# A change to a kernel

A Trainium2 kernel in Tile. Each change is traced through the code before it is run; then its result is given, and at the end why.

## The inputs

From the reference program:

~~~python
D_MODEL = 1024
BATCH = 1
SEQ = 128
DEPTH = 2
DEC_BATCH = 1
DEC_SEQ = 512
PAST_LEN = 128
GRID_W = 64
SC_WIDTH = D_MODEL // 2
SC_KERNEL = 3
N_HEADS = 8
QK_DIM = 64
V_DIM = 2 * QK_DIM
ATTN_WIDTH = N_HEADS * V_DIM
CF_WIDTH = D_MODEL // 2
CF_KERNEL = 31
D_FF = 4 * D_MODEL
N_BRANCH = 3
Q_BLOCK = 128
ROPE_BASE = 10000.0
EPS = 1e-6
IN_SIZES = (SC_WIDTH, SC_WIDTH, SC_WIDTH,
            N_HEADS * 2 * QK_DIM, N_HEADS * 2 * QK_DIM, ATTN_WIDTH,
            2 * CF_WIDTH, D_MODEL, D_MODEL, D_MODEL)
IN_COLS = 3 * SC_WIDTH + 2 * N_HEADS * 2 * QK_DIM + ATTN_WIDTH + 2 * CF_WIDTH + N_BRANCH * D_MODEL
kernel_name = "hybrid_diff_flow_gated_branches_step"
_drawn_inputs = setup_inputs
def setup_inputs(seed: int = 0) -> dict:
    key = jax.random.key(seed)
    ks = jax.random.split(key, 40)
    def nrm(i, shape, scale):
        return jax.random.normal(ks[i], shape, jnp.float32) * scale
    def gain(i, shape):
        return 1.0 + 0.05 * jax.random.normal(ks[i], shape, jnp.float32)
    D, L = D_MODEL, DEPTH
    return {
        "x_prompt": nrm(0, (BATCH, SEQ, D), 1.0),
        "x_sample": nrm(1, (DEC_BATCH, DEC_SEQ, D), 1.0),
        "cache_k": nrm(2, (DEC_BATCH, L, PAST_LEN, N_HEADS, 2, QK_DIM), 1.0),
        "cache_v": nrm(3, (DEC_BATCH, L, PAST_LEN, N_HEADS, V_DIM), 1.0),
        "c": nrm(4, (DEC_BATCH, D), 1.0),
        "c_ctx": nrm(5, (D,), 1.0),
        "w_mod": nrm(6, (L, D, 6 * D), 0.5 * D ** -0.5),
        "b_mod": nrm(7, (L, 6 * D), 0.02),
        "g_pre_mix": gain(8, (L, D)),
        "g_post_mix": gain(9, (L, D)),
        "g_pre_mlp": gain(10, (L, D)),
        "g_post_mlp": gain(11, (L, D)),
        "w_in": nrm(12, (L, D, IN_COLS), D ** -0.5),
        "sc_conv_w": nrm(13, (L, SC_KERNEL, SC_WIDTH), SC_KERNEL ** -0.5),
        "sc_w_out": nrm(14, (L, SC_WIDTH, D), SC_WIDTH ** -0.5),
        "lam_q1": nrm(15, (L, QK_DIM), 0.1),
        "lam_k1": nrm(16, (L, QK_DIM), 0.1),
        "lam_q2": nrm(17, (L, QK_DIM), 0.1),
        "lam_k2": nrm(18, (L, QK_DIM), 0.1),
        "subln_g": gain(19, (L, V_DIM)),
        "attn_w_out": nrm(20, (L, ATTN_WIDTH, D), ATTN_WIDTH ** -0.5),
        "cf_conv_w": nrm(21, (L, CF_KERNEL, CF_WIDTH), CF_KERNEL ** -0.5),
        "cf_conv_b": nrm(22, (L, CF_WIDTH), 0.02),
        "cf_ln_g": gain(23, (L, CF_WIDTH)),
        "cf_ln_b": nrm(24, (L, CF_WIDTH), 0.02),
        "cf_w_out": nrm(25, (L, CF_WIDTH, D), CF_WIDTH ** -0.5),
        "cf_b_out": nrm(26, (L, D), 0.02),
        "w_o": nrm(27, (L, D, D), D ** -0.5),
        "w_ff1": nrm(28, (L, D, D_FF), D ** -0.5),
        "w_ff2": nrm(29, (L, D_FF, D), D_FF ** -0.5),
    }
def setup_inputs(seed=0):
    import zlib
    import numpy as np
    out = dict(_drawn_inputs(seed))
    spreads = {}
    factors = {'g_post_mlp': 3.016,
     'lam_q1': 7.766,
     'lam_k1': 8.0,
     'lam_q2': 26.003,
     'lam_k2': 6.938,
     'subln_g': 24.623,
     'cf_conv_b': 8.0,
     'cf_ln_g': 27.529,
     'cf_ln_b': 64.0,
     'cf_b_out': 47.271,
     'g_post_mix': 2.789}
    for name, (base, spread) in spreads.items():
        noise = np.random.default_rng([zlib.crc32(name.encode()), seed]).standard_normal(out[name].shape)
        drawn = base * np.exp(spread * noise) if base else spread * noise
        out[name] = __import__('jax').numpy.asarray(drawn.astype(out[name].dtype))
    for name, factor in factors.items():
        out[name] = (out[name] * factor).astype(out[name].dtype)
    return out
~~~

## The kernel

This version passes the check below.

~~~python
import math
from contextlib import ExitStack
import numpy as np
import concourse.bass as bass
import concourse.tile as tile
from concourse import mybir
from concourse._compat import with_exitstack
from concourse.masks import make_identity
F32 = mybir.dt.float32
F32R = mybir.dt.float32r
AF = mybir.ActivationFunctionType
ALU = mybir.AluOpType
AX = mybir.AxisListType
P = 128
D = 1024
KD = D // P
DEPTH = 2
TC = 128
TL = 512
T = TC + TL
TH = T // 2
NH = 8
QK = 64
SCT = 4
CFT = 4
SC_K = 3
CF_K = 31
CHUNKS = (4, 8, 8, 8, 4)
GRID_W = 64
EPS = 1e-6
CH = 64
W_BG, W_CG, W_XI, W_Q, W_K, W_ZA, W_ZG, W_GA, W_GB, W_GC = 0, 4, 8, 12, 20, 28, 32, 36, 44, 52
NB_IN = 60
PARAMS = [
    ("g_pre_mix", KD), ("g_post_mix", KD), ("g_pre_mlp", KD), ("g_post_mlp", KD), ("b_mod", 6 * KD),
    ("sc_w", SCT * SC_K), ("cf_w", CFT * CF_K), ("cf_b", CFT), ("ln_g", CFT), ("ln_b", CFT),
    ("cf_b_out", KD), ("subln", 1), ("lam", 4 * QK),
]
OFF = {}
_o = 0
for _n, _s in PARAMS:
    OFF[_n] = (_o, _s)
    _o += _s
NPAR = _o
UW = 688
PAD = CF_K // 2
NU = 49
NW = 5
NRAW = 3
@with_exitstack
def trunk_kernel(ctx: ExitStack, tc: tile.TileContext, xT, crow, wmod, win, wv, wa, wc, wattn, wo, wff1, wff2,
                 par, ck, cv, rope, yT, nk, nv):
    nc = tc.nc
    cst = ctx.enter_context(tc.tile_pool(name="cst", bufs=1))
    lay = ctx.enter_context(tc.tile_pool(name="lay", bufs=2))
    wp = ctx.enter_context(tc.tile_pool(name="wp", bufs=1))
    up = ctx.enter_context(tc.tile_pool(name="up", bufs=1))
    sm = ctx.enter_context(tc.tile_pool(name="sm", bufs=1))
    psP = ctx.enter_context(tc.tile_pool(name="psP", bufs=3, space=bass.MemoryType.PSUM))
    psS = ctx.enter_context(tc.tile_pool(name="psS", bufs=2, space=bass.MemoryType.PSUM))
    dr = ctx.enter_context(tc.tile_pool(name="dr", bufs=1, space=bass.MemoryType.DRAM))
    uid = [0]
    def nm(s):
        uid[0] += 1
        return f"{s}_{uid[0]}"
    def U(dt=F32, w=T):
        return up.tile([P, UW], dt, tag="U", name=nm("u"), bufs=NU)[:, :w]
    def PP():
        return psP.tile([P, 2, 512], F32, tag="P", name=nm("pp"))
    def PS():
        return psS.tile([P, 512], F32, tag="S", name=nm("ps"))
    def f(ap):
        return ap.bitcast(F32)
    def two(ap):
        return ap.rearrange("p (a b) -> p a b", a=2)
    HALF = [(0, TH), (TH, T)]
    SEG = [[(0, TC, 0), (TC, TH, 1)], [(TH, T, 1)]]
    ident = cst.tile([P, P], F32, name="ident")
    make_identity(nc, ident)
    ones = cst.tile([P, P], F32, name="ones")
    nc.vector.memset(ones, 1.0)
    mhalf = cst.tile([P, 5], F32, name="mhalf")
    nc.vector.memset(mhalf, -0.5)
    rp = cst.tile([P, 2, TL], F32, name="rp")
    def raw_load(src):
        r = wp.tile([P, KD * P], F32, tag="raw", name=nm("raw"), bufs=NRAW)
        nc.sync.dma_start(r, src)
        return r
    def wblock(src, eng=None):
        r = raw_load(src)
        wh = wp.tile([P, KD * P], F32R, tag="wh", name=nm("wh"), bufs=NW)
        wl = wp.tile([P, KD * P], F32R, tag="wl", name=nm("wl"), bufs=NW)
        nc.scalar.copy(wh, r)
        (eng or nc.vector).tensor_sub(wl, r, f(wh))
        return wh, wl
    def gemm(outs, wb, rhs, ks, koff=0):
        wh, wl = wb
        n = len(ks)
        for i, k in enumerate(ks):
            hi, lo = rhs[k]
            s = slice((i + koff) * P, (i + koff + 1) * P)
            for o, a, b in outs:
                nc.tensor.matmul(o, wh[:, s], hi[:, a:b], start=(i == 0), stop=False)
            for o, a, b in outs:
                nc.tensor.matmul(o, wh[:, s], lo[:, a:b], start=False, stop=False)
            for o, a, b in outs:
                nc.tensor.matmul(o, wl[:, s], hi[:, a:b], start=False, stop=(i == n - 1))
    R8 = list(range(KD))
    R4 = R8[:4]
    def proj(wb, rhs, ks=R8, koff=0):
        pt = PP()
        gemm([(pt[:, i, :TH], *HALF[i]) for i in range(2)], wb, rhs, ks, koff)
        return pt[:, :, :TH]
    def proj_half(wb, rhs, hf, ks=R8, koff=0):
        pt = PS()
        gemm([(pt[:, :TH], *HALF[hf])], wb, rhs, ks, koff)
        return pt[:, :TH]
    def stat(s, c0, c1, inv_n, power, cuts=None, pos=None):
        n = c1 - c0
        ch = CH if n % P else P
        nch = n // ch
        ps = PS()
        for j in range(nch):
            o = c0 + j * ch
            o = o if pos is None else pos(o)
            nc.tensor.matmul(ps[:ch, j:j + 1], s[:, o:o + ch], ones[:, 0:1], start=True, stop=True)
        v = sm.tile([P, 5], F32, tag="st", name=nm("st"), bufs=4)[:ch, :nch]
        if power:
            nc.vector.tensor_scalar(v, ps[:ch, :nch], inv_n, EPS, op0=ALU.mult, op1=ALU.add)
            nc.gpsimd.tensor_tensor(v, v, mhalf[:ch, :nch], op=ALU.pow)
        else:
            nc.vector.tensor_scalar(v, ps[:ch, :nch], inv_n, None, op0=ALU.mult)
        dg = U()
        dv = dg[:ch, :n].rearrange("p (a b) -> p a b", b=ch)
        nc.vector.tensor_mul(dv, ident[:ch, None, :ch].to_broadcast([ch, nch, ch]),
                             v[:, :, None].to_broadcast([ch, nch, ch]))
        if n == TH:
            pb = PS()
            nc.tensor.matmul(pb[:, :TH], ones[:ch, :], dg[:ch, :TH], start=True, stop=True)
            return pb[:, :TH]
        pb = PP()
        cuts = cuts or HALF
        for i, (a, b) in enumerate(cuts):
            nc.tensor.matmul(pb[:, i, :b - a], ones[:ch, :], dg[:ch, a:b], start=True, stop=True)
        return pb if cuts is not HALF else pb[:, :, :TH]
    def sq_acc(acc, src, a, b, first):
        if first:
            nc.scalar.activation(acc[:, a:b], src, AF.Square)
        else:
            q = U()
            nc.scalar.activation(q[:, a:b], src, AF.Square)
            nc.gpsimd.tensor_add(acc[:, a:b], acc[:, a:b], q[:, a:b])
    def modulate(x, acc, G, B, h, hf):
        a, b = HALF[hf]
        pb = stat(acc, a, b, 1.0 / D, True)
        rs = U()
        nc.scalar.copy(rs[:, a:b], pb)
        for k in range(KD):
            t = U()
            for s, e, g in SEG[hf]:
                nc.vector.scalar_tensor_tensor(t[:, s:e], x[k][:, s:e], G[:, k, g:g + 1], rs[:, s:e],
                                               op0=ALU.mult, op1=ALU.mult)
                nc.scalar.activation(h[k][0][:, s:e], t[:, s:e], AF.Identity, bias=B[:, k, g:g + 1])
                nc.vector.scalar_tensor_tensor(h[k][1][:, s:e], t[:, s:e], B[:, k, g:g + 1], f(h[k][0])[:, s:e],
                                               op0=ALU.add, op1=ALU.subtract)
    def residual(xsrc, m, acc, E, hf, nacc):
        a, b = HALF[hf]
        xs = []
        for k in range(KD):
            xk = U()
            nc.sync.dma_start(xk[:, a:b], xsrc[k][:, a:b])
            xs.append(xk)
        pb = stat(acc, a, b, 1.0 / D, True)
        rs = U()
        nc.scalar.copy(rs[:, a:b], pb)
        for k in range(KD):
            for s, e, g in SEG[hf]:
                nc.vector.scalar_tensor_tensor(m[k][:, s:e], m[k][:, s:e], E[:, k, g:g + 1], rs[:, s:e],
                                               op0=ALU.mult, op1=ALU.mult)
            nc.vector.tensor_add(m[k][:, a:b], m[k][:, a:b], xs[k][:, a:b])
            if nacc is not None:
                sq_acc(nacc, m[k][:, a:b], a, b, k == 0)
    def hl():
        return U(F32R), U(F32R)
    def split(t, hi, lo, eng=None):
        nc.scalar.copy(hi, t)
        nc.vector.tensor_sub(lo, t, f(hi))
    def load_par(l):
        p = lay.tile([P, NPAR], F32, tag="par", name=nm("par"))
        nc.sync.dma_start(p, par[l])
        mod = lay.tile([P, 6 * KD, 2], F32, tag="mod", name=nm("mod"))
        der = lay.tile([P, 4, KD, 2], F32, tag="der", name=nm("der"))
        return p, mod, der
    def pr(p, name, shape=None):
        o, s = OFF[name]
        a = p[:, o:o + s]
        return a if shape is None else a.rearrange(shape[0], **shape[1])
    def cond():
        cb = [[U(w=D // 2) for _ in range(2)] for _ in range(2)]
        for g in range(2):
            for i in range(2):
                nc.sync.dma_start(cb[g][i], crow[:, g, i * D // 2:(i + 1) * D // 2])
                nc.scalar.activation(cb[g][i], cb[g][i], AF.Silu)
        return cb
    def modvec(l, st, j, cb):
        p, mod, der = st
        part = sm.tile([P, KD, 2, 2], F32, tag="part", name=nm("part"), bufs=2)
        for m in range(KD):
            r = raw_load(wmod[l, j * KD + m])
            for g in range(2):
                for i in range(2):
                    junk = U(w=D // 2)
                    nc.vector.tensor_tensor_reduce(out=junk, in0=r[:, i * D // 2:(i + 1) * D // 2], in1=cb[g][i],
                                                   op0=ALU.mult, op1=ALU.add, scale=1.0, scalar=0.0,
                                                   accum_out=part[:, m, g, i:i + 1])
        sl = mod[:, j * KD:(j + 1) * KD, :]
        o = OFF["b_mod"][0] + j * KD
        nc.vector.tensor_add(sl, part[:, :, :, 0], p[:, o:o + KD, None].to_broadcast([P, KD, 2]))
        nc.vector.tensor_add(sl, sl, part[:, :, :, 1])
        which = {1: (0, "g_pre_mix"), 2: (1, "g_post_mix"), 4: (2, "g_pre_mlp"), 5: (3, "g_post_mlp")}.get(j)
        if which is not None:
            i, gn = which
            g = pr(p, gn)[:, :, None].to_broadcast([P, KD, 2])
            if j in (1, 4):
                nc.vector.scalar_tensor_tensor(der[:, i], sl, 1.0, g, op0=ALU.add, op1=ALU.mult)
            else:
                nc.vector.tensor_mul(der[:, i], sl, g)
    st = [None, None]
    st[0] = load_par(0)
    x = [U() for _ in range(KD)]
    acc = U()
    for k in range(KD):
        nc.sync.dma_start(x[k], xT[k])
        sq_acc(acc, x[k], 0, T, k == 0)
    cb = cond()
    modvec(0, st[0], 1, cb)
    modvec(0, st[0], 0, cb)
    nc.sync.dma_start(rp, rope)
    h = [hl() for _ in range(KD)]
    for hf in range(2):
        modulate(x, acc, st[0][2][:, 0], st[0][1][:, 0:KD], h, hf)
    xsrc = xT
    for l in range(DEPTH):
        p, mod, der = st[l]
        lam_init = 0.8 - 0.6 * math.exp(-0.3 * l)
        def mt(i):
            return wblock(win[l, i])
        cw = pr(p, "cf_w", ("p (a b) -> p a b", dict(b=CF_K)))
        def pads(g):
            nc.gpsimd.memset(g[:, 0:PAD], 0.0)
            nc.gpsimd.memset(g[:, PAD + TC:2 * PAD + TC], 0.0)
            nc.gpsimd.memset(g[:, 2 * PAD + T:3 * PAD + T], 0.0)
        def pos(t):
            return t if t < TC else t + PAD
        ZW = T + PAD
        def conv(g, j):
            z = U(w=ZW)
            nc.scalar.activation(z, g[:, PAD:PAD + ZW], AF.Identity, bias=pr(p, "cf_b")[:, j:j + 1],
                                 scale=cw[:, j, PAD:PAD + 1])
            cz.append(z)
            for k in range(CF_K):
                if k != PAD:
                    nc.vector.scalar_tensor_tensor(z, g[:, k:k + ZW], cw[:, j, k:k + 1], z, op0=ALU.mult, op1=ALU.add)
                    yield
        cz = []
        gt = []
        wbs = [mt(i) for j in range(2) for i in (W_ZG + j, W_ZA + j)]
        for j in range(2):
            gt.append(U(w=UW))
            pads(gt[j])
        for hf in range(2):
            for j in range(2):
                pg = proj_half(wbs[2 * j], h, hf)
                pa = proj_half(wbs[2 * j + 1], h, hf)
                a = HALF[hf][0]
                for s, e, _ in SEG[hf]:
                    o = gt[j][:, PAD + pos(s):PAD + pos(s) + e - s]
                    nc.scalar.activation(o, pg[:, s - a:e - a], AF.Sigmoid)
                    nc.vector.tensor_mul(o, pa[:, s - a:e - a], o)
        def cgate(j):
            gt.append(U(w=UW))
            pads(gt[j])
            pg = proj(mt(W_ZG + j), h)
            pa = proj(mt(W_ZA + j), h)
            for i in range(2):
                a = HALF[i][0]
                for s, e, _ in SEG[i]:
                    o = gt[j][:, PAD + pos(s):PAD + pos(s) + e - s]
                    nc.scalar.activation(o, pg[:, i, s - a:e - a], AF.Sigmoid)
                    nc.vector.tensor_mul(o, pa[:, i, s - a:e - a], o)
        def taps():
            for j in range(CFT):
                yield from conv(gt[j], j)
        tap = taps()
        lv = pr(p, "lam", ("p (a b) -> p a b", dict(a=4)))
        ls = sm.tile([P, 4], F32, tag="lam", name=nm("lam"), bufs=2)
        for i in range(2):
            nc.vector.tensor_tensor_reduce(out=U(w=QK), in0=lv[:, 2 * i], in1=lv[:, 2 * i + 1], op0=ALU.mult,
                                           op1=ALU.add, scale=1.0, scalar=0.0, accum_out=ls[:, i:i + 1])
        nc.scalar.activation(ls[:, 0:2], ls[:, 0:2], AF.Exp)
        nc.vector.tensor_sub(ls[:, 2:3], ls[:, 1:2], ls[:, 0:1])
        nc.vector.tensor_scalar(ls[:, 3:4], ls[:, 2:3], lam_init, None, op0=ALU.subtract)
        nlam = ls[:, 3:4]
        gsub = sm.tile([P, 1], F32, tag="gsub", name=nm("gsub"), bufs=2)
        nc.vector.tensor_scalar(gsub, pr(p, "subln"), 1.0 - lam_init, None, op0=ALU.mult)
        WENG = nc.gpsimd
        def v_pair(pi):
            wbs = [wblock(wv[l, 2 * pi + i], WENG) for i in range(2)]
            vt = [hl() for _ in range(2)]
            vc = [sm.tile([P, 2, P], F32R, tag="vc", name=nm("vc"), bufs=4) for _ in range(2)]
            vo = sm.tile([P, 2 * P], F32, tag="vo", name=nm("vo"), bufs=2)
            cvt = sm.tile([P, 2 * P], F32, tag="cvt", name=nm("cvt"), bufs=2)
            nc.sync.dma_start(cvt, cv[l, :, 2 * pi * P:(2 * pi + 2) * P])
            for i in range(2):
                split(cvt[:, i * P:(i + 1) * P], vt[i][0][:, 0:P], vt[i][1][:, 0:P])
            for t0 in range(0, 5, 2):
                tts = [t for t in (t0, t0 + 1) if t < 5]
                pt = PP()
                for ti, tt in enumerate(tts):
                    o = pt[:, ti, :2 * P]
                    for k in range(KD):
                        wh, wl = wbs[k // 4]
                        s = slice((k % 4) * 2 * P, (k % 4 + 1) * 2 * P)
                        ts = slice(tt * P, (tt + 1) * P)
                        nc.tensor.matmul(o, h[k][0][:, ts], wh[:, s], start=(k == 0), stop=False)
                        nc.tensor.matmul(o, h[k][0][:, ts], wl[:, s], start=False, stop=False)
                        nc.tensor.matmul(o, h[k][1][:, ts], wh[:, s], start=False, stop=(k == KD - 1))
                for ti, tt in enumerate(tts):
                    if tt == 0:
                        nc.scalar.copy(vo, pt[:, ti, :2 * P])
                        nc.sync.dma_start(nv[l, :, 2 * pi * P:(2 * pi + 2) * P], vo)
                        for i in range(2):
                            split(vo[:, i * P:(i + 1) * P], vc[i][:, 0], vc[i][:, 1])
                lt = [t for t in tts if t > 0]
                i0 = lt[0] - t0
                for i in range(2):
                    src = pt[:, i0:i0 + len(lt), i * P:(i + 1) * P]
                    ds = [vt[i][c][:, lt[0] * P:(lt[-1] + 1) * P].rearrange("p (a b) -> p a b", b=P) for c in range(2)]
                    nc.scalar.copy(ds[0], src)
                    nc.vector.tensor_sub(ds[1], src, f(ds[0]))
            return vt, vc
        def qk_head(hd, isk):
            pt = proj(wblock(win[l, (W_K if isk else W_Q) + hd], WENG), h)
            r = U()
            if isk:
                nc.scalar.copy(two(r), pt)
            else:
                nc.scalar.activation(two(r), pt, AF.Copy, scale=QK ** -0.5)
            sw = U(w=TL)
            for q4 in range(4):
                o = q4 * 32
                i = (q4 ^ 1) * 32
                nc.sync.dma_start(sw[o:o + 32, :], r[i:i + 32, TC:])
            nc.gpsimd.tensor_mul(sw, sw, rp[:, 1])
            t = U(w=TL)
            nc.gpsimd.tensor_mul(t, r[:, TC:], rp[:, 0])
            nc.vector.tensor_add(t, t, sw)
            hi, lo = hl()
            if not isk:
                split(t, hi[:, :TL], lo[:, :TL])
                split(r[:, :TC], hi[:, TL:], lo[:, TL:])
                return [(hi, lo)]
            split(t, hi[:, TC:], lo[:, TC:])
            ckt = sm.tile([P, P], F32, tag="ckt", name=nm("ckt"), bufs=2)
            nc.sync.dma_start(ckt, ck[l, hd])
            split(ckt, hi[:, :TC], lo[:, :TC])
            nc.sync.dma_start(nk[l, hd], r[:, :TC])
            kc = sm.tile([P, 2, P], F32R, tag="kc", name=nm("kc"), bufs=2)
            split(r[:, :TC], kc[:, 0], kc[:, 1])
            return [(hi, lo), kc]
        def softmax(S, n, view):
            mx = sm.tile([P, 2], F32, tag="mx", name=nm("mx"), bufs=4)
            su = sm.tile([P, 2], F32, tag="su", name=nm("su"), bufs=4)
            pp = [U() for _ in range(2)]
            for c in range(2):
                nc.vector.tensor_reduce(mx[:, c:c + 1], S[c], axis=AX.XY if view else AX.X, op=ALU.max, negate=True)
                o = pp[c][:, :n]
                nc.scalar.activation(two(o) if view else o, S[c], AF.Exp, bias=mx[:, c:c + 1],
                                     accum_out=su[:, c:c + 1])
            nc.vector.reciprocal(su, su)
            nc.vector.tensor_mul(su[:, 1:2], su[:, 1:2], nlam)
            nc.gpsimd.tensor_scalar(pp[1][:, :n], pp[1][:, :n], su[:, 1:2], None, op0=ALU.mult)
            nc.vector.scalar_tensor_tensor(pp[0][:, :n], pp[0][:, :n], su[:, 0:1], pp[1][:, :n],
                                           op0=ALU.mult, op1=ALU.add)
            return pp[0]
        def three(out, A, B, start, stop):
            nc.tensor.matmul(out, A[0], B[0], start=start, stop=False)
            nc.tensor.matmul(out, A[0], B[1], start=False, stop=False)
            nc.tensor.matmul(out, A[1], B[0], start=False, stop=stop)
        def scores(qp, kp, qt):
            S = []
            qs = slice(qt * P, (qt + 1) * P)
            for c in range(2):
                pt = PP()
                r = slice(c * QK, (c + 1) * QK)
                for i in range(2):
                    ks = slice(i * TH, (i + 1) * TH)
                    three(pt[:, i, :TH], (qp[0][r, qs], qp[1][r, qs]), (kp[0][r, ks], kp[1][r, ks]), True, True)
                S.append(pt[:, :, :TH])
            return softmax(S, T, True)
        def ctx_scores(qp, kc):
            pt = PP()
            qs = slice(TL, T)
            for c in range(2):
                r = slice(c * QK, (c + 1) * QK)
                three(pt[:, c, :TC], (qp[0][r, qs], qp[1][r, qs]), (kc[r, 0], kc[r, 1]), True, True)
            return softmax([pt[:, c, :TC] for c in range(2)], TC, False)
        def values(aa, ac, v, vc):
            o = U()
            po = PS()
            for kt in range(5):
                ks = slice(kt * P, (kt + 1) * P)
                pa = PS()
                for qt in range(4):
                    nc.tensor.transpose(pa[:, qt * P:(qt + 1) * P], aa[qt][:, ks], ident)
                ah, al = hl()
                nc.scalar.copy(ah[:, :TL], pa)
                nc.vector.tensor_sub(al[:, :TL], pa, f(ah)[:, :TL])
                three(po, (v[0][:, ks], v[1][:, ks]), (ah[:, :TL], al[:, :TL]), kt == 0, kt == 4)
            nc.scalar.copy(o[:, TC:], po)
            pa = PS()
            nc.tensor.transpose(pa[:, :TC], ac[:, :TC], ident)
            ah, al = hl()
            nc.scalar.copy(ah[:, :TC], pa[:, :TC])
            nc.vector.tensor_sub(al[:, :TC], pa[:, :TC], f(ah)[:, :TC])
            po = PS()
            three(po[:, :TC], (vc[:, 0], vc[:, 1]), (ah[:, :TC], al[:, :TC]), True, True)
            nc.scalar.copy(o[:, :TC], po[:, :TC])
            return o
        def subln(o, dst):
            q = U()
            nc.scalar.activation(q, o, AF.Square)
            pb = stat(q, 0, T, 1.0 / P, True)
            nc.vector.scalar_tensor_tensor(two(o), two(o), gsub, pb, op0=ALU.mult, op1=ALU.mult)
            nc.sync.dma_start(dst, o)
        on = [dr.tile([P, T], F32, name=nm("on")) for _ in range(NH)]
        ntap = 0
        v = v_pair(0)
        k, kc = qk_head(0, True)
        (q,) = qk_head(0, False)
        for hd in range(NH):
            more = hd + 1 < NH
            aa = [scores(q, k, 0)]
            if more:
                k1, kc1 = qk_head(hd + 1, True)
            aa.append(scores(q, k, 1))
            aa.append(scores(q, k, 2))
            if more:
                (q1,) = qk_head(hd + 1, False)
            aa.append(scores(q, k, 3))
            ac = ctx_scores(q, kc)
            if hd % 2 == 1 and more:
                vn = v_pair((hd + 1) // 2)
            if hd in (2, 4):
                cgate(2 if hd == 2 else 3)
            o = values(aa, ac, v[0][hd % 2], v[1][hd % 2])
            for _ in range(15):
                next(tap, None)
            subln(o, on[hd])
            if more:
                q, k, kc = q1, k1, kc1
                if hd % 2 == 1:
                    v = vn
        for _ in tap:
            pass
        sw_ = pr(p, "sc_w", ("p (a b) -> p a b", dict(b=SC_K)))
        u = []
        for j in range(SCT):
            pc = proj(mt(W_CG + j), h)
            cg = U()
            nc.scalar.copy(two(cg), pc)
            px = proj(mt(W_XI + j), h)
            nc.vector.tensor_mul(two(cg), px, two(cg))
            y = U()
            nc.scalar.activation(y, cg, AF.Copy, scale=sw_[:, j, 1:2])
            for k in (0, 2):
                s = k - 1
                for b0, b1 in ((0, TC), (TC, T)):
                    o0, o1 = b0 + max(0, -s), b1 - max(0, s)
                    nc.vector.scalar_tensor_tensor(y[:, o0:o1], cg[:, o0 + s:o1 + s], sw_[:, j, k:k + 1], y[:, o0:o1],
                                                   op0=ALU.mult, op1=ALU.add)
            pb = proj(mt(W_BG + j), h)
            nc.vector.tensor_mul(two(y), pb, two(y))
            uh = hl()
            split(y, *uh)
            u.append(uh)
        if l == 0:
            cb = cond()
            for j in (2, 3, 4):
                modvec(l, st[l], j, cb)
        def merge(wsrc, gate, rhs, bias):
            res = []
            for d in range(KD):
                pg = proj(mt(gate + d), h)
                sg = U()
                nc.scalar.activation(two(sg), pg, AF.Sigmoid)
                if d % 2 == 0:
                    wb = wblock(wsrc[l, d // 2])
                py = proj(wb, rhs, R4, 4 * (d % 2))
                if bias is None:
                    nc.vector.tensor_mul(two(sg), py, two(sg))
                else:
                    nc.vector.scalar_tensor_tensor(two(sg), py, bias[:, d:d + 1], two(sg), op0=ALU.add, op1=ALU.mult)
                res.append(sg)
            return res
        mp = merge(wa, W_GA, u, None)
        s1 = U(w=ZW)
        nc.gpsimd.tensor_add(s1, cz[0], cz[1])
        s2 = U(w=ZW)
        nc.gpsimd.tensor_add(s2, cz[2], cz[3])
        nc.gpsimd.tensor_add(s1, s1, s2)
        pb = stat(s1, 0, T, 1.0 / (CFT * P), False, cuts=((0, TC), (TC, T)), pos=pos)
        acc = U()
        zc = []
        for j in range(CFT):
            t = U()
            nc.vector.tensor_sub(t[:, :TC], cz[j][:, :TC], pb[:, 0, :TC])
            nc.vector.tensor_sub(t[:, TC:], cz[j][:, TC + PAD:], pb[:, 1, :TL])
            sq_acc(acc, t, 0, T, j == 0)
            zc.append(t)
        cz = zc
        pb = stat(acc, 0, T, 1.0 / (CFT * P), True)
        z = []
        for j in range(CFT):
            nc.vector.tensor_mul(two(cz[j]), two(cz[j]), pb)
            nc.scalar.activation(cz[j], cz[j], AF.Silu, bias=pr(p, "ln_b")[:, j:j + 1], scale=pr(p, "ln_g")[:, j:j + 1])
            zh = hl()
            split(cz[j], *zh)
            z.append(zh)
        for d, g in enumerate(merge(wc, W_GC, z, pr(p, "cf_b_out"))):
            nc.gpsimd.tensor_add(mp[d], mp[d], g)
        o = []
        for hd in range(NH):
            r = U()
            nc.sync.dma_start(r, on[hd])
            oh = hl()
            split(r, *oh)
            o.append(oh)
        m = []
        for d in range(KD):
            pg = proj(mt(W_GB + d), h)
            sg = U()
            nc.scalar.activation(two(sg), pg, AF.Sigmoid)
            py = proj(wblock(wattn[l, d]), o)
            nc.vector.tensor_mul(two(sg), py, two(sg))
            nc.vector.tensor_add(sg, sg, mp[d])
            mh = hl()
            split(sg, *mh)
            m.append(mh)
        def tail(blk, rhs, ks, base, xsrc, E, need):
            acc = U()
            nacc = U() if need else None
            out = base if base is not None else [U() for _ in range(KD)]
            def done(d, hf, pt):
                a, b = HALF[hf]
                if base is None:
                    nc.scalar.copy(out[d][:, a:b], pt)
                else:
                    nc.vector.tensor_add(out[d][:, a:b], out[d][:, a:b], pt)
                sq_acc(acc, out[d][:, a:b], a, b, d == 0)
            def grp(ds):
                per = KD // len(ks)
                wbs = [wblock(blk(i)) for i in range(ds[0] // per, (ds[-1] + 1) // per)]
                return [(d, wbs[(d - ds[0]) // per], (d % per) * len(ks)) for d in ds]
            nfirst = 4 if len(ks) == KD else 8
            for d in range(0, KD - nfirst, KD // len(ks)):
                for d_, wb, ko in grp(list(range(d, d + KD // len(ks)))):
                    for hf in range(2):
                        done(d_, hf, proj_half(wb, rhs, hf, ks, ko))
            g = grp(list(range(KD - nfirst, KD)))
            for hf in range(2):
                for d, wb, ko in g:
                    done(d, hf, proj_half(wb, rhs, hf, ks, ko))
                residual(xsrc, out, acc, E, hf, nacc)
                yield hf, nacc, out
        h = [hl() for _ in range(KD)]
        xnew = [dr.tile([P, T], F32, name=nm("xs")) for _ in range(KD)]
        for hf, nacc, xt in tail(lambda d: wo[l, d], m, R8, None, xsrc, der[:, 1], True):
            a, b = HALF[hf]
            modulate(xt, nacc, der[:, 2], mod[:, 3 * KD:4 * KD], h, hf)
            for k in range(KD):
                nc.sync.dma_start(xnew[k][:, a:b], xt[k][:, a:b])
        xsrc = xnew
        if l + 1 < DEPTH:
            st[l + 1] = load_par(l + 1)
            cb = cond()
            modvec(l, st[l], 5, cb)
            for j in (1, 0, 2, 3, 4, 5):
                modvec(l + 1, st[l + 1], j, cb)
        ya = [None] * KD
        def relu2(src, dst, v, a, b):
            r = U()
            nc.scalar.activation(v(r[:, a:b]), src, AF.Relu)
            nc.scalar.activation(dst[0][:, a:b], r[:, a:b], AF.Square)
            nc.vector.tensor_mul(r[:, a:b], r[:, a:b], r[:, a:b])
            nc.vector.tensor_sub(dst[1][:, a:b], r[:, a:b], f(dst[0])[:, a:b])
        ff0, blk0 = 0, 0
        for cx, cn in enumerate(CHUNKS):
            ff = [hl() for _ in range(cn)]
            ks = list(range(cn))
            if cx == 0:
                wbs = [wblock(wff1[l, ff0 + i]) for i in range(cn)]
                for hf in range(2):
                    for i in range(cn):
                        relu2(proj_half(wbs[i], h, hf), ff[i], lambda ap: ap, *HALF[hf])
            else:
                for i in range(cn):
                    relu2(proj(wblock(wff1[l, ff0 + i]), h), ff[i], two, 0, T)
            ff0 += cn
            per = KD // cn
            if cx < len(CHUNKS) - 1:
                for d in range(KD):
                    if d % per == 0:
                        wb = wblock(wff2[l, blk0 + d // per])
                    py = proj(wb, ff, ks, (d % per) * cn)
                    if cx == 0:
                        ya[d] = U()
                        nc.scalar.copy(two(ya[d]), py)
                    else:
                        nc.vector.tensor_add(two(ya[d]), two(ya[d]), py)
                blk0 += KD // per
                continue
            last = l + 1 == DEPTH
            if not last:
                h = [hl() for _ in range(KD)]
                xnew = [dr.tile([P, T], F32, name=nm("xs")) for _ in range(KD)]
            for hf, nacc, xt in tail(lambda d: wff2[l, blk0 + d], ff, ks, ya, xsrc, der[:, 3], not last):
                a, b = HALF[hf]
                if not last:
                    modulate(xt, nacc, st[l + 1][2][:, 0], st[l + 1][1][:, 0:KD], h, hf)
                for k in range(KD):
                    nc.sync.dma_start((yT if last else xnew)[k][:, a:b], xt[k][:, a:b])
            xsrc = xnew
def _blocks(w):
    K, M = w.shape
    return w.reshape(K // P, P, M // P, P).transpose(2, 1, 0, 3).reshape(M // P, P, K)
def _pairs(w):
    b = _blocks(w)
    return b.reshape(-1, 2, P, b.shape[2]).transpose(0, 2, 1, 3).reshape(-1, P, 2 * b.shape[2])
_DPERM = np.concatenate([np.arange(0, 16), np.arange(32, 48), np.arange(16, 32), np.arange(48, 64)])
def _rope_tables():
    quarter = QK // 4
    inv = (10000.0 ** (-np.arange(quarter, dtype=np.float32) / quarter)).astype(np.float32)
    t = np.arange(TL)
    row = (t // GRID_W).astype(np.float32)
    col = (t % GRID_W).astype(np.float32)
    ang = np.concatenate([inv[:, None] * row[None], inv[:, None] * col[None]], 0).astype(np.float32)
    c = np.cos(ang).astype(np.float32)
    s = np.sin(ang).astype(np.float32)
    cos = np.concatenate([c, c, c, c], 0)
    sin = np.concatenate([-s, s, -s, s], 0)
    return np.ascontiguousarray(np.stack([cos, sin], 1))
def _layout(inp):
    a = {k: np.asarray(v) for k, v in inp.items()}
    L = DEPTH
    out = {}
    xall = np.concatenate([a["x_prompt"][0], a["x_sample"][0]], 0)
    out["xT"] = xall.T.reshape(KD, P, T)
    out["crow"] = np.broadcast_to(np.stack([a["c_ctx"], a["c"][0]])[None], (P, 2, D))
    out["wmod"] = a["w_mod"].transpose(0, 2, 1).reshape(L, 6 * KD, P, D)
    win, wv = [], []
    for l in range(L):
        w = a["w_in"][l]
        qp = (np.arange(2 * NH)[:, None] * QK + _DPERM[None]).reshape(-1)
        cols = np.concatenate([np.arange(0, 1536), 1536 + qp, 2560 + qp, np.arange(4608, 8704)])
        win.append(_blocks(w[:, cols]))
        v = w[:, 3584:4608].reshape(2, 4, P, 4, 2 * P)
        wv.append(v.transpose(3, 0, 2, 1, 4).reshape(8, P, D))
    out["win"] = np.stack(win)
    out["wv"] = np.stack(wv)
    out["wa"] = np.stack([_pairs(a["sc_w_out"][l]) for l in range(L)])
    out["wc"] = np.stack([_pairs(a["cf_w_out"][l]) for l in range(L)])
    out["wattn"] = np.stack([_blocks(a["attn_w_out"][l]) for l in range(L)])
    out["wo"] = np.stack([_blocks(a["w_o"][l]) for l in range(L)])
    out["wff1"] = np.stack([_blocks(a["w_ff1"][l]) for l in range(L)])
    ff2 = []
    for l in range(L):
        k0, bl = 0, []
        for n in CHUNKS:
            w = a["w_ff2"][l][k0 * P:(k0 + n) * P]
            bl.append(_blocks(w) if n == KD else _pairs(w))
            k0 += n
        ff2.append(np.concatenate(bl))
    out["wff2"] = np.stack(ff2)
    def col(v):
        return v.reshape(-1, P).T
    pars = []
    for l in range(L):
        d = {
            "g_pre_mix": col(a["g_pre_mix"][l]), "g_post_mix": col(a["g_post_mix"][l]),
            "g_pre_mlp": col(a["g_pre_mlp"][l]), "g_post_mlp": col(a["g_post_mlp"][l]), "b_mod": col(a["b_mod"][l]),
            "sc_w": a["sc_conv_w"][l].reshape(SC_K, SCT, P).transpose(2, 1, 0).reshape(P, -1),
            "cf_w": a["cf_conv_w"][l].reshape(CF_K, CFT, P).transpose(2, 1, 0).reshape(P, -1),
            "cf_b": col(a["cf_conv_b"][l]), "ln_g": col(a["cf_ln_g"][l]), "ln_b": col(a["cf_ln_b"][l]),
            "cf_b_out": col(a["cf_b_out"][l]), "subln": col(a["subln_g"][l]),
            "lam": np.broadcast_to(np.concatenate([a["lam_q1"][l], a["lam_k1"][l], a["lam_q2"][l], a["lam_k2"][l]])[None],
                                   (P, 4 * QK)),
        }
        pars.append(np.concatenate([d[n] for n, _ in PARAMS], 1))
    out["par"] = np.stack(pars)
    out["ck"] = a["cache_k"][0].transpose(0, 2, 3, 4, 1)[:, :, :, _DPERM].reshape(L, NH, P, P)
    out["cv"] = a["cache_v"][0].reshape(L, P, D)
    out["rope"] = _rope_tables()
    return {k: np.ascontiguousarray(v) for k, v in out.items()}
_INS = ["xT", "crow", "wmod", "win", "wv", "wa", "wc", "wattn", "wo", "wff1", "wff2", "par", "ck", "cv", "rope"]
_OUTS = [(KD, P, T), (DEPTH, NH, P, P), (DEPTH, P, D)]
def kernel(**inputs):
    import concourse.bacc as _bacc
    from concourse.bass_utils import run_bass_kernel_spmd as _run
    lay = _layout(inputs)
    nc = _bacc.Bacc("TRN2", target_bir_lowering=False, num_devices=1)
    arrays, args = {}, []
    for name in _INS:
        arrays[f"in_{name}_dram"] = lay[name]
        args.append(nc.dram_tensor(f"in_{name}_dram", lay[name].shape, mybir.dt.from_np(lay[name].dtype),
                                   kind="ExternalInput").ap())
    for i, shape in enumerate(_OUTS):
        args.append(nc.dram_tensor(f"out_{i}_dram", shape, F32, kind="ExternalOutput").ap())
    with tile.TileContext(nc) as tc:
        trunk_kernel(tc, *args)
    r = _run(nc, [arrays], core_ids=[0]).results[0]
    y = np.asarray(r["out_0_dram"]).reshape(D, T).T
    nk = np.asarray(r["out_1_dram"]).reshape(DEPTH, NH, 2, QK, TC)
    nk = nk[:, :, :, np.argsort(_DPERM)].transpose(0, 4, 1, 2, 3)
    nv = np.asarray(r["out_2_dram"]).reshape(DEPTH, TC, NH, P)
    return (np.ascontiguousarray(y[:TC])[None], np.ascontiguousarray(y[TC:])[None],
            np.ascontiguousarray(nk)[None], np.ascontiguousarray(nv)[None])
~~~

## The check

Each version is built for the chip and then run in the instruction-level simulator with its race detector on. The run must end, and the outputs must be finite and agree with the reference within bounds. A version can fail by a data race, a semaphore race, a deadlock, NaN or inf, wrong values, a read of memory that it has not written, or a refusal by the build. The simulator fills memory that was never written with NaN and refuses most reads of bytes that still belong to an earlier tile. Tile gives a tile its slot at its first write; tiles of one tag take their slots in the order in which the code first writes them, while other ready work may be reordered; a deadlock over slots is found when the kernel is built.

## Change 1, to the kernel above

~~~diff
--- before.py
+++ after.py
@@ -47,18 +47,314 @@
 NU = 49
 NW = 5
 NRAW = 3
+LOOK = 40
+class Buf:
+    def __init__(self, pool, tag, shape, dt, name, bufs):
+        self.pool, self.tag, self.shape, self.dt, self.name, self.bufs = pool, tag, shape, dt, name, bufs
+        self.writes, self.reads = [], []
+        self.first = self.last = None
+        self.ap = None
+    def real(self):
+        if self.ap is None:
+            kw = {} if self.tag is None else dict(tag=self.tag, bufs=self.bufs)
+            self.ap = self.pool.tile(self.shape, self.dt, name=self.name, **kw)
+        return self.ap
+class View:
+    def __init__(self, buf, el, steps=()):
+        self.buf, self.el, self.steps = buf, el, steps
+    @property
+    def shape(self):
+        return self.el.shape
+    def __getitem__(self, k):
+        return View(self.buf, self.el[k], self.steps + (lambda a: a[k],))
+    def rearrange(self, pattern, **kw):
+        if pattern.split("->")[0].strip() != "p (a b)":
+            raise ValueError(pattern)
+        n = self.el.shape[1]
+        a = kw["a"] if "a" in kw else n // kw["b"]
+        return View(self.buf, self.el.reshape(self.el.shape[0], a, n // a),
+                    self.steps + (lambda x: x.rearrange(pattern, **kw),))
+    def bitcast(self, dt):
+        return View(self.buf, self.el, self.steps + (lambda x: x.bitcast(dt),))
+    def to_broadcast(self, shape):
+        return View(self.buf, np.broadcast_to(self.el, shape), self.steps + (lambda x: x.to_broadcast(shape),))
+    def real(self):
+        a = self.buf.real()
+        for s in self.steps:
+            a = s(a)
+        return a
+    def region(self):
+        w = int(np.prod(self.buf.shape[1:]))
+        e = self.el
+        g = 1 if w <= 512 else 16
+        cols = 0
+        for c in set(((e[0] % w) // g).reshape(-1).tolist()):
+            cols |= 1 << c
+        return cols, int(e.flat[0]) // w, int(e.flat[-1]) // w
+class Pool:
+    def __init__(self, pool, bufs=None, psum=False):
+        self.pool, self.bufs, self.psum = pool, bufs, psum
+    def tile(self, shape, dt, tag=None, name=None, bufs=None):
+        b = Buf(self.pool, tag, list(shape), dt, name, bufs or self.bufs)
+        b.psum = self.psum
+        return View(b, np.arange(int(np.prod(shape)), dtype=np.int32).reshape(shape))
+class Op:
+    __slots__ = ("i", "eng", "calls", "dur", "deps", "users", "new", "free", "prio", "left", "ready", "start", "end", "acts")
+class Engine:
+    def __init__(self, rec, name):
+        self.rec, self.name = rec, name
+    def __getattr__(self, method):
+        return lambda *a, **k: self.rec.add(self.name, method, a, k)
+SETS = {"Exp": "exp", "Sigmoid": "sigmoid", "Silu": "silu"}
+SEM = 0.08
+class Recorder:
+    def __init__(self, nc):
+        self.nc = nc
+        self.ops = []
+        self.group = None
+        self.late = 0
+        for e in ("tensor", "vector", "scalar", "gpsimd", "sync"):
+            setattr(self, e, Engine(self, e))
+    def cost(self, eng, method, outs, ins, kw, args):
+        def n(v):
+            return int(np.prod(v.shape[1:]))
+        psum = any(v.buf.psum for v in outs + ins)
+        m = max(n(v) for v in outs[:1] + ins)
+        if eng == "tensor":
+            c = max(n(outs[0]), 64) / 2400
+            if method == "matmul" and ins[0].buf.dt == F32:
+                c *= 4
+            return c
+        if eng == "vector":
+            if method == "reciprocal":
+                return 0.065 + m / 120
+            if not psum and method in ("tensor_copy", "tensor_scalar"):
+                return 0.065 + m / 1920
+            if method == "tensor_tensor_reduce":
+                return 0.13 + m / 960
+            return 0.067 + m / 960
+        if eng == "scalar":
+            c = (0.053 if psum else 0.095) + m / 1200
+            return c + 0.19 if "accum_out" in kw else c
+        if eng == "gpsimd":
+            if kw.get("op") == ALU.pow:
+                return 0.1 + m * 0.2
+            if method == "memset":
+                return 0.1 + m / 900
+            return 0.155 + m * 2.1e-3
+        return 0.06
+    def add(self, eng, method, args, kw):
+        vs = [("out", args[0])] if args and isinstance(args[0], View) else []
+        if "out" in kw and isinstance(kw["out"], View):
+            vs.append(("out", kw["out"]))
+        if isinstance(kw.get("accum_out"), View):
+            vs.append(("out", kw["accum_out"]))
+        rest = list(args if "out" in kw else args[1:]) + [v for k, v in kw.items() if k not in ("out", "accum_out")]
+        outs = [v for _, v in vs]
+        ins = [v for v in rest if isinstance(v, View)]
+        nbytes = 0
+        if eng == "sync":
+            sz = (outs + ins)[0].shape
+            nbytes = 4 * int(np.prod(sz))
+        dur = self.cost(eng, method, outs, ins, kw, args)
+        op = self.group
+        if op is None:
+            op = self.new(eng)
+        op.calls.append((method, args, kw))
+        op.dur += dur
+        if nbytes:
+            op.acts = ("dma", nbytes)
+        if eng == "scalar":
+            fn = [a.name for a in rest if isinstance(a, AF)]
+            op.acts = SETS.get(fn[0]) if fn else None
+        for v in ins:
+            self.access(op, v, False)
+        for v in outs:
+            self.access(op, v, True)
+        return op
+    def new(self, eng):
+        op = Op()
+        op.i, op.eng, op.calls, op.dur, op.deps, op.users = len(self.ops), eng, [], 0.0, set(), []
+        op.new, op.free, op.acts, op.prio = [], [], None, len(self.ops) + self.late
+        self.ops.append(op)
+        return op
+    def begin(self):
+        self.group = self.new("tensor")
+    def done(self):
+        self.group = None
+    def access(self, op, v, write):
+        b = v.buf
+        cols, p0, p1 = v.region()
+        def hit(r):
+            return r[0] & cols and r[1] <= p1 and p0 <= r[2] and r[3] is not op
+        for r in b.writes:
+            if hit(r):
+                op.deps.add(r[3])
+        if write:
+            for r in b.reads:
+                if hit(r):
+                    op.deps.add(r[3])
+            def over(r):
+                return r[0] & ~cols == 0 and p0 <= r[1] and r[2] <= p1
+            b.writes = [r for r in b.writes if not over(r)]
+            b.reads = [r for r in b.reads if not over(r)]
+            b.writes.append((cols, p0, p1, op))
+        else:
+            b.reads.append((cols, p0, p1, op))
+        if b.tag is not None:
+            if b.first is None:
+                b.first = op
+                op.new.append(b)
+            b.last = op
+    def schedule(self):
+        import heapq
+        ops = self.ops
+        order = {}
+        bufs = [b for op in ops for b in op.new]
+        for b in bufs:
+            q = order.setdefault(b.tag, [])
+            b.rank = len(q)
+            q.append(b)
+            b.got = False
+            b.users = 0
+        touch = {}
+        for op in ops:
+            op.users, op.left = [], len(op.deps)
+        for op in ops:
+            for d in op.deps:
+                d.users.append(op)
+        for op in ops:
+            for _, a, k in op.calls:
+                for v in list(a) + list(k.values()):
+                    if isinstance(v, View) and v.buf.tag is not None:
+                        touch.setdefault(v.buf, set()).add(op)
+        uses = {}
+        for b, s in touch.items():
+            b.users = len(s)
+            b.end = 0.0
+            for op in s:
+                uses.setdefault(op, []).append(b)
+        free = {t: [0.0] * q[0].bufs for t, q in order.items()}
+        head = {t: 0 for t in order}
+        clock = {e: 0.0 for e in ("tensor", "vector", "scalar", "gpsimd", "sync")}
+        table = [None]
+        dma = [0.0]
+        pend = {e: [] for e in clock}
+        for op in ops:
+            op.ready = 0.0
+            if not op.left:
+                heapq.heappush(pend[op.eng], (op.prio, op.i, op))
+        seq = []
+        def slot_time(op):
+            t = 0.0
+            need = {}
+            for b in uses.get(op, ()):
+                if not b.got:
+                    need.setdefault(b.tag, []).append(b)
+            for tag, bs in need.items():
+                q = order[tag]
+                last = max(b.rank for b in bs)
+                h = head[tag]
+                while h < len(q) and q[h].got:
+                    h += 1
+                head[tag] = h
+                k = sum(1 for r in range(h, last + 1) if not q[r].got)
+                fr = free[tag]
+                if len(fr) < k:
+                    return None
+                t = max(t, sorted(fr)[k - 1])
+            return t
+        n = len(ops)
+        while len(seq) < n:
+            best = None
+            for e, hp in pend.items():
+                if not hp:
+                    continue
+                c = clock[e]
+                pick, start = None, 1e18
+                looked = 0
+                for pr, i, op in heapq.nsmallest(LOOK, hp):
+                    t = max(c, op.ready)
+                    if t >= start:
+                        continue
+                    if any(not b.got for b in uses.get(op, ())):
+                        s = slot_time(op)
+                        if s is None:
+                            continue
+                        t = max(t, s)
+                    if t < start - 1e-9:
+                        pick, start = op, t
+                        if t <= c:
+                            break
+                if pick is not None and (best is None or start < best[0]):
+                    best = (start, pick)
+            if best is None:
+                raise RuntimeError("no operation can go: pools too small")
+            start, op = best
+            e = op.eng
+            hp = pend[e]
+            hp.remove((op.prio, op.i, op))
+            heapq.heapify(hp)
+            dur = op.dur
+            if e == "scalar" and op.acts is not None and op.acts != table[0]:
+                dur += 1.3
+                table[0] = op.acts
+            op.start = start
+            clock[e] = start + dur
+            if e == "sync":
+                d0 = max(start + dur + 0.5, dma[0])
+                dma[0] = d0 + op.acts[1] / 340e3
+                op.end = dma[0] + 1.6
+            else:
+                op.end = start + dur + (0.17 if e == "tensor" else 0.0)
+            for b in uses.get(op, ()):
+                if b.got:
+                    continue
+                b.got = True
+                fr = free[b.tag]
+                fr.sort()
+                k = max(j for j, t in enumerate(fr) if t <= start + 1e-9)
+                fr.pop(k)
+            for b in uses.get(op, ()):
+                b.users -= 1
+                b.end = max(b.end, op.end)
+                if not b.users:
+                    free[b.tag].append(b.end + SEM)
+            seq.append(op)
+            for u in op.users:
+                u.left -= 1
+                lat = op.end if u.eng != e or e == "sync" else clock[e]
+                u.ready = max(u.ready, lat + (SEM if u.eng != e else 0.0))
+                if not u.left:
+                    heapq.heappush(pend[u.eng], (u.prio, u.i, u))
+        self.time = max(clock.values())
+        seq.sort(key=lambda o: o.start)
+        return seq
+    def emit(self):
+        def r(v):
+            return v.real() if isinstance(v, View) else v
+        for op in self.schedule():
+            eng = getattr(self.nc, op.eng)
+            for m, a, k in op.calls:
+                getattr(eng, m)(*[r(v) for v in a], **{x: r(v) for x, v in k.items()})
 @with_exitstack
 def trunk_kernel(ctx: ExitStack, tc: tile.TileContext, xT, crow, wmod, win, wv, wa, wc, wattn, wo, wff1, wff2,
                  par, ck, cv, rope, yT, nk, nv):
-    nc = tc.nc
-    cst = ctx.enter_context(tc.tile_pool(name="cst", bufs=1))
-    lay = ctx.enter_context(tc.tile_pool(name="lay", bufs=2))
-    wp = ctx.enter_context(tc.tile_pool(name="wp", bufs=1))
-    up = ctx.enter_context(tc.tile_pool(name="up", bufs=1))
-    sm = ctx.enter_context(tc.tile_pool(name="sm", bufs=1))
-    psP = ctx.enter_context(tc.tile_pool(name="psP", bufs=3, space=bass.MemoryType.PSUM))
-    psS = ctx.enter_context(tc.tile_pool(name="psS", bufs=2, space=bass.MemoryType.PSUM))
-    dr = ctx.enter_context(tc.tile_pool(name="dr", bufs=1, space=bass.MemoryType.DRAM))
+    rcst = ctx.enter_context(tc.tile_pool(name="cst", bufs=1))
+    ident_ = rcst.tile([P, P], F32, name="ident")
+    make_identity(tc.nc, ident_)
+    nc = Recorder(tc.nc)
+    def pool(name, bufs=1, psum=False):
+        kw = dict(space=bass.MemoryType.PSUM) if psum else {}
+        return Pool(ctx.enter_context(tc.tile_pool(name=name, bufs=bufs, **kw)), bufs, psum)
+    cst = Pool(rcst)
+    lay = pool("lay", 2)
+    wp = pool("wp")
+    up = pool("up")
+    sm = pool("sm")
+    psP = pool("psP", 3, True)
+    psS = pool("psS", 2, True)
+    dr = Pool(ctx.enter_context(tc.tile_pool(name="dr", bufs=1, space=bass.MemoryType.DRAM)))
     uid = [0]
     def nm(s):
         uid[0] += 1
@@ -76,7 +372,7 @@
     HALF = [(0, TH), (TH, T)]
     SEG = [[(0, TC, 0), (TC, TH, 1)], [(TH, T, 1)]]
     ident = cst.tile([P, P], F32, name="ident")
-    make_identity(nc, ident)
+    ident.buf.ap = ident_
     ones = cst.tile([P, P], F32, name="ones")
     nc.vector.memset(ones, 1.0)
     mhalf = cst.tile([P, 5], F32, name="mhalf")
@@ -99,12 +395,14 @@
         for i, k in enumerate(ks):
             hi, lo = rhs[k]
             s = slice((i + koff) * P, (i + koff + 1) * P)
+            nc.begin()
             for o, a, b in outs:
                 nc.tensor.matmul(o, wh[:, s], hi[:, a:b], start=(i == 0), stop=False)
             for o, a, b in outs:
                 nc.tensor.matmul(o, wh[:, s], lo[:, a:b], start=False, stop=False)
             for o, a, b in outs:
                 nc.tensor.matmul(o, wl[:, s], hi[:, a:b], start=False, stop=(i == n - 1))
+            nc.done()
     R8 = list(range(KD))
     R4 = R8[:4]
     def proj(wb, rhs, ks=R8, koff=0):
@@ -631,6 +929,10 @@
                 for k in range(KD):
                     nc.sync.dma_start((yT if last else xnew)[k][:, a:b], xt[k][:, a:b])
             xsrc = xnew
+    with tc.manual_schedule():
+        nc.emit()
+    global LAST
+    LAST = nc
 def _blocks(w):
     K, M = w.shape
     return w.reshape(K // P, P, M // P, P).transpose(2, 1, 0, 3).reshape(M // P, P, K)
~~~

### Trace

1. Hunks in order.
 - Constants: `LOOK = 40` is added, then `Buf`, `View`, `Pool`, `Op`, `Engine` and `Recorder`. These record engine calls, compute a list schedule, and replay it.
 - Pools: the same names and sizes; P is 3×2 banks and S is 2 banks. `ident_` is a real tile filled before recording.
 - `ident.buf.ap = ident_` replaces `make_identity(nc, ident)`.
 - `gemm`: each k becomes one PE operation through `begin`/`done`.
 - End: `tc.manual_schedule()` wraps `nc.emit()`.
 No tile shape, `bufs` value or arithmetic instruction changes.

2. Do recorded names reach the right bytes? `View.__getitem__` carries a numpy index array and the lambda for the real AP. `k` is a parameter of that call, so there is no late binding. `rearrange` is used only with `"p (a b) -> p a b"`, given a=2, a=4, b=CF_K, b=SC_K, b=ch or b=P; `a = n // kw["b"]` covers these. `to_broadcast` on `ident[:ch, None, :ch]` is a legal numpy broadcast. DRAM arguments such as `xT` stay real APs, and every DMA has at least one View, so `(outs + ins)[0]` and the `max` in `cost` have an element. The keyword form `tensor_tensor_reduce(out=..., accum_out=...)` registers both outputs.

3. Who writes `ident` before its first read? `make_identity(tc.nc, ident_)` is issued before `emit`, and `Buf.real` returns `ident_` because `ap` is not None. `ones` and `mhalf` have recorded memsets, and their readers hit those write records. `rp` is written by its recorded DMA.

4. Does the coarse region lose an ordering? For U, w=688, g=16, so 43 granules. Write A on one half of a granule followed by write B on the other half: `hit` makes B depend on A, then `over` may drop A. A later reader of A's columns hits B and inherits A through B. Dropped reads were dependencies of B as well. Partitions use first and last values, as in `sw[o:o + 32, :]`: rows 0–31, 32–63 and so on. Coarseness adds edges but removes no order.

5. Does the emitted order respect those edges? `u.ready` is at least the dependency's `start + dur`, and every duration is positive. Thus `seq.sort(key=lambda o: o.start)` places a dependency strictly first, on the same engine too. The semaphores remain Tile's, derived from actual accesses. The cost model sets no wait; a wrong duration changes only speed.

6. Could more tiles of a tag be live than there are slots? A free entry is `b.end + SEM`, appended only when `b.users` reaches 0. A newcomer pops an entry no later than its own start. Every user of the old buffer therefore precedes the newcomer in `seq`. For S: entries [0,0]; `pg` and `pa` of the first gate pair take both; the third must take the time after the sigmoid, or after the multiply reading `pa`. Live count stays 2. Can a second writer of a buffer start before the operation that claimed the slot? The global minimum start is picked, and new ready times and new free entries lie above it. Popping the largest entry not above that start also leaves a blocked candidate's time above it, so no such inversion appears.

7. Can the scheduler reach "no operation can go"? The earliest unfinished operation in code order has all dependencies done and heads its engine's heap, so `LOOK` cannot hide it. All lower ranks are already taken. If a higher rank went early, `slot_time` demanded k free entries, counting every untaken lower rank, so a slot is reserved. Otherwise only tiles live in code order are held, which requires code-order liveness to fit.

8. Liveness, by hand.
 - `wh`/`wl`: at most 4 blocks (`grp`, first chunk, `wbs`) against 5. `raw`: 1 against 3.
 - `vc`: one left of the old pair and the two of the next, 3 against 4. `kc`: `kc` and `kc1`, 2 against 2.
 - P: two `pt` in `scores`, against 3. S: `po` plus `pa`, 2 against 2; in `stat`, `ps` is finished before `pb` is written.
 - U in the heads, hd=3: h 16, gt 2, cz 2, q/k/q1/k1 8, v and vn 8, aa 4, ac 1, o 1, ah/al 2: 44 of 49.
 - U in the wattn loop, d=6: h 16, o 16, mp 2, m 12, sg 1 = 47; `mp[6]` ends at the add, then mh 2 gives 48. At d=7, h ends with `pg`, before `sg`.
 - U in `tail`, hf 0: m 16, out 8, acc and nacc 2, xs 8 = 34; afterwards xs go and h adds 16: 42 plus `rs` and `t`.
 - FF: h 16, ff 16, ya 8 = 40 plus `r`.
 Everything fits in strict code order, so step 7 holds.

9. Accumulation chains split by `begin`: can another matmul clear the bits? The Trainium skill's PSUM page says `first_mm` clears the whole 2 KiB bank over the written quadrants. In `proj`, the two halves sit at `pt[:, 0]` and `pt[:, 1]`, separate banks, and S tiles own a bank each. Successive k groups write the same columns, so the write records chain them. `v_pair` uses a bank per `ti`; its ungrouped matmuls chain likewise. `stat` columns can be permuted inside one bank, but each is a single start/stop result, and cleared bits do not erase data. In `values`, four transposes share a bank and accumulate nothing. `po` is another tile.

10. Row tiles: `scores` has c=0 on partitions 0–63 and c=1 on 64–127. Each c has its own `pt`; in `ctx_scores`, each c has its own bank. The rule against two row tiles in one bank at once is kept. Reusing a slot requires its readers to have ended.

11. DRAM tiles: `on` and `xs` have tag None and unique names; eight `on` live together both before and after. Writes and later reads hit in `access`, and replay exposes them to Tile. `yT`, `nk` and `nv` are only written, to disjoint places.

12. Laziness: `real()` calls `tile()` at the first replayed access. Is that access ever a read? Readers depend on earlier writes of the same bytes, and accumulators such as `acc` start with a Square write. `gt` pads and bodies are all written before `conv` reads g[k:k+655], top 685, within 15+640+30=685.

13. Emission gives one total order for all engines, with slot reuse after the last users. Waits point backwards, so no cycle forms. `tc.manual_schedule` and `.name` on an activation function are not shown in code; no verdict against them can rest there.

14. Weighing: no fault found. The riskiest new access is the first write into a reused U or PSUM slot in the permuted order. It is closed by `free[b.tag].append(b.end + SEM)` together with `k = sum(1 for r in range(h, last + 1) if not q[r].got)`. The version is expected to pass; the residual risk is the unseen manual mode.

Verdict before the run: it passes the check (chance of passing: 83 in 100).

### Result

The version passed the check.

## Why change 1 passed

A near version deadlocked:

~~~text
DeadlockException: Deadlock detected!
Tile u_224_1230 (needed by I-1231, InstActivation from kernel.py::336) is waiting for a slot of tag 'U' of pool 'up' (bufs=49); all of that tag's slots are held by u_106_423, u_107_430, u_108_428, u_109_436, u_110_434, u_111_445, u_112_467, u_113_471, u_114_473, u_115_480, u_116_499, u_117_508, u_118_510, u_119_517, u_120_533, u_121_541, u_160_87, u_161_100, u_188_378, u_189_405, u_190_519, u_191_673, u_206_214, u_207_413, u_217_1096, u_218_1114, u_223_1202, u_2271_133, u_2272_144, u_230_1181, u_231_1179, u_232_220, u_233_678, u_2547_149, u_2724_152, u_308_525, u_309_682, u_400_718, u_401_726, [cut]
[cut]
~~~

From that version to this one:

~~~diff
--- before.py
+++ after.py
@@ -249,6 +249,7 @@
             t = 0.0
             need = {}
-            for b in op.new:
-                need.setdefault(b.tag, []).append(b)
+            for b in uses.get(op, ()):
+                if not b.got:
+                    need.setdefault(b.tag, []).append(b)
             for tag, bs in need.items():
                 q = order[tag]
@@ -277,5 +278,5 @@
                     if t >= start:
                         continue
-                    if op.new:
+                    if any(not b.got for b in uses.get(op, ())):
                         s = slot_time(op)
                         if s is None:
@@ -307,5 +308,7 @@
             else:
                 op.end = start + dur + (0.17 if e == "tensor" else 0.0)
-            for b in op.new:
+            for b in uses.get(op, ()):
+                if b.got:
+                    continue
                 b.got = True
                 fr = free[b.tag]
~~~

The place most likely to break was the slot count for tiles with several independent writers. In `qk_head`, `split(ckt, hi[:, :TC], lo[:, :TC])` does not depend on the earlier `split(t, hi[:, TC:], lo[:, TC:])`, so the scheduler may run it first. Tile gives the slot at the first emitted write.

This version matches that: the gate, `slot_time` and the claim all go through `uses.get(op, ())` and `b.got`, so whichever operation touches the buffer first must find a slot for it and for every untaken lower rank, and pops one.

The near version used `op.new`, which names only the first toucher in code order. A later toucher scheduled early was not gated and popped nothing, yet `real()` made the tile there. The model then counted too many free slots for lower ranks, while the higher rank was already in. Its message fits: `u_224_1230` waits for one of 49 slots while tiles with much later names, such as `u_2547_149` and `u_2724_152`, hold some. Which tile went uncounted first is not printed; a partly written tile as above is likely.

The rule is in the code and the message: the modelled claim must fall on the operation where the emitted program first writes the tile. This is a checker result and settles nothing about the chip.

The trace in hindsight. Step 6 decided it: a newcomer starts only after an old buffer's users end. It asked about "a second writer of a buffer" but answered from start times. It never quoted the `uses.get(op, ())` loop, which claims at whichever touch comes first, so the near version's fault was only half closed. Its example for S is also wrong: the first S tiles are `ps` and `pb` in the `stat` calls of the opening `modulate`, so the entries are no longer [0,0] when `pg` and `pa` claim theirs. The bound of two live tiles is not affected.

Step 8 is false at "v and vn 8": `v[0][0]` of the pair is last read at hd=2, so at hd=3 the pairs hold 2 + 4 = 6. Its 44 also counts q and k, whose last reads precede `values`; the live total there is 16+2+2+4+6+4+1+1+2 = 38. Both fit in 49.

Step 13 left `tc.manual_schedule` and `.name` open as not printed; the pass settles them for the checker.

To carry over. When a kernel replays recorded operations in its own order, check that its slot model claims a tile at the first scheduled touch, not the first in code order, wherever a tile has several independent writers.
